# A change to a kernel

A Trainium2 kernel in Tile. Each change is traced through the code before it is run; then its result is given, and at the end why.

## The inputs

From the reference program:

~~~python
D_MODEL = 1024
BATCH = 1
SEQ = 256
DEPTH = 2
MEM_LEN = 256
CHUNK = 64
Q_BLOCK = 128
ROPE_THETA = 10000.0
EPS = 1e-6
NEG_BIG = -1e30
DIFF_HEADS = 8
DIFF_HD = 64
DIFF_VD = 2 * DIFF_HD
DIFF_W = DIFF_HEADS * DIFF_VD
LRU_W = D_MODEL
LRU_BLOCKS = 8
LRU_BW = LRU_W // LRU_BLOCKS
CONV_W = 4
RG_C = 8.0
XATTN_HEADS = 4
XATTN_HD = D_MODEL // XATTN_HEADS
XATTN_W = XATTN_HEADS * XATTN_HD
N_BRANCH = 3
D_FF = 4 * D_MODEL
IN_SPLITS = (
    2 * DIFF_HEADS * DIFF_HD,
    2 * DIFF_HEADS * DIFF_HD,
    DIFF_W,
    LRU_W,
    LRU_W,
    XATTN_W,
    N_BRANCH * D_MODEL,
)
N_IN = sum(IN_SPLITS)
kernel_name = 'hybrid_diffattn_rglru_memxattn_gated'
_drawn_inputs = setup_inputs
def setup_inputs(seed: int = 0) -> dict:
    key = jax.random.key(seed)
    ks = iter(jax.random.split(key, 40))
    f32 = jnp.float32
    def nrm(shape, scale):
        return jax.random.normal(next(ks), shape, f32) * scale
    def gain(shape):
        return 1.0 + 0.05 * jax.random.normal(next(ks), shape, f32)
    x = jax.random.normal(next(ks), (BATCH, SEQ, D_MODEL), f32)
    mem = jax.random.normal(next(ks), (BATCH, MEM_LEN, D_MODEL), f32)
    u = jax.random.uniform(next(ks), (DEPTH, LRU_W), f32, minval=0.9, maxval=0.999)
    a0 = u ** (1.0 / RG_C)
    rg_lambda = jnp.log(a0) - jnp.log1p(-a0)
    return {
        'x': x,
        'mem': mem,
        'norm_mix_pre': gain((DEPTH, D_MODEL)),
        'norm_mix_post': gain((DEPTH, D_MODEL)),
        'norm_mlp_pre': gain((DEPTH, D_MODEL)),
        'norm_mlp_post': gain((DEPTH, D_MODEL)),
        'norm_mem': gain((DEPTH, D_MODEL)),
        'w_in': nrm((DEPTH, D_MODEL, N_IN), D_MODEL ** -0.5),
        'b_gate': nrm((DEPTH, N_BRANCH, D_MODEL), 0.1),
        'lambda_q1': nrm((DEPTH, DIFF_HD), 0.1),
        'lambda_k1': nrm((DEPTH, DIFF_HD), 0.1),
        'lambda_q2': nrm((DEPTH, DIFF_HD), 0.1),
        'lambda_k2': nrm((DEPTH, DIFF_HD), 0.1),
        'diff_subln': gain((DEPTH, DIFF_VD)),
        'conv_w': nrm((DEPTH, CONV_W, LRU_W), CONV_W ** -0.5),
        'conv_b': nrm((DEPTH, LRU_W), 0.02),
        'rg_wa': nrm((DEPTH, LRU_BLOCKS, LRU_BW, LRU_BW), LRU_BW ** -0.5),
        'rg_ba': nrm((DEPTH, LRU_W), 0.1),
        'rg_wi': nrm((DEPTH, LRU_BLOCKS, LRU_BW, LRU_BW), LRU_BW ** -0.5),
        'rg_bi': nrm((DEPTH, LRU_W), 0.1),
        'rg_lambda': rg_lambda,
        'w_kv_mem': nrm((DEPTH, D_MODEL, 2 * XATTN_W), D_MODEL ** -0.5),
        'w_proj_attn': nrm((DEPTH, DIFF_W, D_MODEL), DIFF_W ** -0.5),
        'w_proj_lru': nrm((DEPTH, LRU_W, D_MODEL), LRU_W ** -0.5),
        'w_proj_mem': nrm((DEPTH, XATTN_W, D_MODEL), XATTN_W ** -0.5),
        'w_out': nrm((DEPTH, D_MODEL, D_MODEL), D_MODEL ** -0.5),
        'w_mlp_up': nrm((DEPTH, D_MODEL, D_FF), D_MODEL ** -0.5),
        'w_mlp_down': nrm((DEPTH, D_FF, D_MODEL), D_FF ** -0.5),
    }
def setup_inputs(seed=0):
    import zlib
    import numpy as np
    out = dict(_drawn_inputs(seed))
    spreads = {}
    factors = {'norm_mem': 6.607,
     'lambda_k1': 13.75,
     'rg_ba': 28.264,
     'rg_bi': 13.903,
     'diff_subln': 5.463,
     'conv_b': 4.204,
     'lambda_q2': 8.0,
     'lambda_k2': 8.0,
     'rg_wa': 2.879}
    for name, (base, spread) in spreads.items():
        noise = np.random.default_rng([zlib.crc32(name.encode()), seed]).standard_normal(out[name].shape)
        drawn = base * np.exp(spread * noise) if base else spread * noise
        out[name] = __import__('jax').numpy.asarray(drawn.astype(out[name].dtype))
    for name, factor in factors.items():
        out[name] = (out[name] * factor).astype(out[name].dtype)
    return out
~~~

## The kernel

This version passes the check below. Lines that stand in the diff are not repeated here, as marked.

~~~python
import math
from contextlib import ExitStack
import concourse.bass as bass
import concourse.tile as tile
from concourse import mybir
from concourse._compat import with_exitstack
from concourse.masks import make_identity
F32 = mybir.dt.float32
F32R = mybir.dt.float32r
I32 = mybir.dt.int32
AF = mybir.ActivationFunctionType
ALU = mybir.AluOpType
AX = mybir.AxisListType
DEPTH = 2
D = 1024
S = 256
HEADS = 8
XH = 4
EPS = 1e-6
NEG_BIG = -1e30
# ... lines 21 to 34 stand in the diff
        for j in range(4):
            out += [("g%d" % b, j), (pj, j)]
    out += [("wo", j) for j in range(4)]
    return out
def kv_plan(l):
    return [("mk", j) for j in range(4)] + [("mv", j) for j in range(4)]
def full_plan():
    out = []
    for l in range(DEPTH):
        out += [(l,) + c for c in layer_plan(l)]
        if l + 1 < DEPTH:
            out += [(l + 1,) + c for c in kv_plan(l + 1)[:4]]
        out += [(l, "up", j) for j in range(16)]
        out += [(l, "dn", j) for j in range(16)]
        if l + 1 < DEPTH:
            out += [(l + 1,) + c for c in kv_plan(l + 1)[4:]]
    return out
@with_exitstack
def trunk(ctx, tc, x_in, mem_in, w_in, par_in, lamv_in, post_in, rope_in, out):
    nc = tc.nc
# ... lines 55 to 62 stand in the diff
    ps_sc = ctx.enter_context(tc.tile_pool(name="pssc", bufs=1, space=bass.MemoryType.PSUM))
    ps_at = ctx.enter_context(tc.tile_pool(name="psat", bufs=2, space=bass.MemoryType.PSUM))
    def a8(name, dt=F32):
        return p_a8.tile([128, 2048], dt, tag="a8", name=name)
    def f8(t):
        return t.rearrange("p (k n) -> p k n", k=8)
    def tmp(name, dt=F32):
        return p_tmp.tile([128, 512], dt, tag="tmp", name=name)
    def sm(name, n):
        return p_sm.tile([128, n], F32, tag="sm_" + name, name=name)
    def sc():
        return ps_sc.tile([128, 1024], F32, tag="sc", name="sc")
    def acc():
        return ps_acc.tile([128, 512], F32, tag="acc", name="acc")
    def at():
# ... lines 78 to 90 stand in the diff
        t = a8("mem%d" % l)
        for i in range(2):
            nc.sync.dma_start(out=t[:, i * 1024:(i + 1) * 1024], in_=mem_in[i * 128:(i + 1) * 128, :])
        mem_t[l] = t
    load_mem(0)
    xt = const.tile([128, 2, 1024], F32, name="xt")
    for i in range(2):
        nc.sync.dma_start(out=xt[:, i, :], in_=x_in[i * 128:(i + 1) * 128, :])
    plan = full_plan()
    state = {"dma": 0, "split": 0, "use": 0}
    raw_t, hl_t = {}, {}
    def issue_dma(i):
        if plan[i][1] == "rg":
            t = a8("rgw")
        else:
# ... lines 106 to 143 stand in the diff
            dve.tensor_tensor(lo, src, hi.bitcast(F32), op=ALU.subtract)
# ... lines 145 to 169 stand in the diff
        a = sm("na", n)
        dve.tensor_scalar(v, ss, mul, EPS, op0=ALU.mult, op1=ALU.add)
        dve.tensor_scalar(y.bitcast(I32), v.bitcast(I32), 1, None, op0=ALU.logical_shift_right)
        dve.tensor_scalar(y.bitcast(I32), y.bitcast(I32), -1, 0x5F3759DF, op0=ALU.mult, op1=ALU.add)
        for _ in range(3):
            dve.tensor_tensor(a, y, y, op=ALU.mult)
# ... lines 176 to 226 stand in the diff
        dve.tensor_scalar(nba, par[:, :, P_BA, :], -1.0, None, op0=ALU.mult)
        dve.tensor_scalar(hbi, par[:, :, P_BI, :], 0.5, None, op0=ALU.mult)
        dve.tensor_scalar(hbg, par[:, :, P_BG:P_BG + 3, :], 0.5, None, op0=ALU.mult)
        lm = par[:, :, P_LAM, :]
        e = sm("spe", npar).rearrange("p (l k) -> p l k", l=DEPTH)
        s = sm("sps", npar).rearrange("p (l k) -> p l k", l=DEPTH)
        q = sm("spq", npar).rearrange("p (l k) -> p l k", l=DEPTH)
        o = sm("spo", npar).rearrange("p (l k) -> p l k", l=DEPTH)
        act.activation(out=e, in_=lm, func=AF.Abs)
        act.activation(out=e, in_=e, func=AF.Exp, scale=-1.0)
        dve.tensor_scalar(s, e, 2.0, None, op0=ALU.add)
        dve.reciprocal(s, s)
        dve.tensor_tensor(s, s, e, op=ALU.mult)
        dve.tensor_tensor(q, s, s, op=ALU.mult)
        dve.tensor_scalar(o, q, 1.0 / 13, 1.0 / 11, op0=ALU.mult, op1=ALU.add)
        for d in (9, 7, 5, 3, 1):
            dve.tensor_tensor(o, o, q, op=ALU.mult)
            dve.tensor_scalar(o, o, 1.0 / d, None, op0=ALU.add)
        dve.tensor_tensor(o, o, s, op=ALU.mult)
# ... lines 246 to 252 stand in the diff
        act.activation(out=sv, in_=sv, func=AF.Exp)
        for l in range(DEPTH):
            li = 0.8 - 0.6 * math.exp(-0.3 * l)
            dve.tensor_tensor(lam[:, l:l + 1], sv[:, 2 * l:2 * l + 1], sv[:, 2 * l + 1:2 * l + 2], op=ALU.subtract)
# ... lines 257 to 273 stand in the diff
        mh, ml = mhat.pop(l)
# ... lines 275 to 286 stand in the diff
        kh, kl = (f8(t) for t in kmem.pop(l))
        vh, vl = (t.rearrange("p (t n) -> p t n", t=2) for t in vmem.pop(l))
        yh, yl = ym
        for h in range(XH):
            ps = at()
            for t in range(2):
                o = ps[:, t * 256:(t + 1) * 256]
                ts = slice(t * 128, (t + 1) * 128)
                n = 0
                for k in (2 * h, 2 * h + 1):
                    for a, b in ((qh, kh), (qh, kl), (ql, kh)):
                        pe.matmul(o, a[:, k, ts], b[:, k, :], start=(n == 0), stop=(n == 5))
                        n += 1
            nm = sm("xnm", 2)
            dve.tensor_reduce(nm, ps.rearrange("p (t n) -> p t n", t=2), axis=AX.X, op=ALU.max, negate=True)
            e = tmp("xe")
            s = sm("xs", 2)
            for t in range(2):
                act.activation(out=e[:, t * 256:(t + 1) * 256], in_=ps[:, t * 256:(t + 1) * 256], func=AF.Exp,
                               bias=nm[:, t:t + 1], accum_out=s[:, t:t + 1])
            r = sm("xr", 2)
            dve.reciprocal(r, s)
            for t in range(2):
                dve.tensor_scalar(e[:, t * 256:(t + 1) * 256], e[:, t * 256:(t + 1) * 256], r[:, t:t + 1], None,
                                  op0=ALU.mult)
            yield
            pt = at()
            for m in range(2):
                for t in range(2):
                    pe.transpose(pt[:, m * 256 + t * 128:m * 256 + (t + 1) * 128],
                                 e[:, t * 256 + m * 128:t * 256 + (m + 1) * 128], ident)
            ph, pl = tmp("xph", F32R), tmp("xpl", F32R)
            split_to(ph, pl, pt)
            yield
            po = at()
            for i in range(2):
                o = po[:, i * 256:(i + 1) * 256]
                fs = slice((2 * h + i) * 128, (2 * h + i + 1) * 128)
                n = 0
                for m in range(2):
                    ms = slice(m * 256, (m + 1) * 256)
                    for a, b in ((vh, ph), (vh, pl), (vl, ph)):
                        pe.matmul(o, a[:, m, fs], b[:, ms], start=(n == 0), stop=(n == 5))
                        n += 1
            sl = slice(h * 512, (h + 1) * 512)
            split_to(yh[:, sl], yl[:, sl], po)
            yield
    def conv(l, j, ps, xc):
        for i in range(2):
            f = 2 * j + i
            o = f8(xc)[:, f, :]
            z = ps[:, i * 256:(i + 1) * 256]
            cw = [par[:, l, P_CONV + c, f:f + 1] for c in range(4)]
            act.activation(out=o, in_=z, func=AF.Identity, scale=cw[3], bias=par[:, l, P_CB, f:f + 1])
            for c in (2, 1, 0):
                d = 3 - c
# ... lines 343 to 369 stand in the diff
            for i in range(2):
                f = 2 * j + i
                pe.matmul(pi[:, i * 256:(i + 1) * 256], wv[:, 1, f, :], xv[:, f, :], start=True, stop=True)
            for i in range(2):
# ... lines 374 to 393 stand in the diff
        yield
        yh, yl = yl_
        for j in range(4):
            sl = slice(j * 512, (j + 1) * 512)
            dve.scalar_tensor_tensor(xc[:, sl], xc[:, sl], 0.5, g2[:, sl], op0=ALU.mult, op1=ALU.mult)
            split_to(yh[:, sl], yl[:, sl], xc[:, sl])
            yield
    def rope_T(which, n, t, ps, dst):
        cs = rope[:, t, 2 * which, :].unsqueeze(1).to_broadcast([128, 8, 64])
        sn = rope[:, t, 2 * which + 1, :]
        z = ps.rearrange("p (g d) -> p g d", g=8)
        m1, m2 = tmp("rp1"), tmp("rp2")
        v1, v2 = (m.rearrange("p (g d) -> p g d", g=8) for m in (m1, m2))
        dve.tensor_tensor(v1, z, cs, op=ALU.mult)
        dve.tensor_tensor(v2[:, :, 0:32], z[:, :, 32:64], sn[:, 0:32].unsqueeze(1).to_broadcast([128, 8, 32]), op=ALU.mult)
        dve.tensor_tensor(v2[:, :, 32:64], z[:, :, 0:32], sn[:, 32:64].unsqueeze(1).to_broadcast([128, 8, 32]), op=ALU.mult)
        dve.tensor_tensor(m1, m1, m2, op=ALU.add)
        pt = at()
        for i in range(4):
            pe.transpose(pt[:, i * 128:(i + 1) * 128], m1[:, i * 128:(i + 1) * 128], ident)
        act.copy(f8(dst)[:, 4 * n:4 * n + 4, t * 128:(t + 1) * 128], pt.rearrange("p (h t) -> p h t", h=4))
    def attn(l, qT, kT, va, ya):
        qv, kv = f8(qT), f8(kT)
        vv = va.rearrange("p (t n) -> p t n", t=2)
        yh, yl = (f8(t) for t in ya)
        for g in range(2):
            pts = []
            for h in range(4 * g, 4 * g + 4):
                pb = []
                ps = sc().rearrange("p (c n) -> p c n", c=2)
                for b in range(2):
                    nk = 128 * (b + 1)
                    sv = ps[:, :, 128 * b:128 * b + nk]
                    for c in range(2):
                        cs = slice(64 * c, 64 * c + 64)
                        pe.matmul(sv[:, c, :], qv[cs, h, b * 128:(b + 1) * 128], kv[cs, h, 0:nk],
                                  start=True, stop=True)
                    dve.memset(sv[0:64, :, nk - 64:nk], NEG_BIG)
                    nm = sm("anm", 2)
                    dve.tensor_reduce(nm, sv, axis=AX.X, op=ALU.max, negate=True)
                    e = tmp("ae")
                    ss = sm("as", 2)
                    for c in range(2):
                        act.activation(out=e[:, c * nk:(c + 1) * nk], in_=sv[:, c, :], func=AF.Exp,
                                       bias=nm[:, c:c + 1], accum_out=ss[:, c:c + 1])
                    r = sm("ar", 2)
                    dve.reciprocal(r, ss)
                    dve.tensor_scalar(e[:, nk:2 * nk], e[:, nk:2 * nk], r[:, 1:2], lam[:, l:l + 1], op0=ALU.mult,
                                      op1=ALU.mult)
                    dve.scalar_tensor_tensor(e[:, 0:nk], e[:, 0:nk], r[:, 0:1], e[:, nk:2 * nk], op0=ALU.mult,
                                             op1=ALU.subtract)
                    pb.append(e)
                    yield
                pt = at()
# ... lines 448 to 454 stand in the diff
            for b in range(2):
                po = at()
                for i in range(4):
                    h = 4 * g + i
                    o = po[:, i * 128:(i + 1) * 128]
                    hs = slice(h * 128, (h + 1) * 128)
                    for m in range(b + 1):
                        c0 = 128 * (b + m)
                        pe.matmul(o, pts[i][:, c0:c0 + 128], vv[:, m, hs], start=(m == 0), stop=(m == b))
                sq = tmp("asq")
                act.activation(out=sq, in_=po, func=AF.Square)
                ss = sm("ass", 4)
                dve.tensor_reduce(ss, sq.rearrange("p (h d) -> p h d", h=4), axis=AX.X, op=ALU.add)
                r = rsqrt(ss, 4, 1.0 / 128)
                o = tmp("ao")
                dve.tensor_tensor(o.rearrange("p (h d) -> p h d", h=4), po.rearrange("p (h d) -> p h d", h=4),
                                  r.unsqueeze(2).to_broadcast([128, 4, 128]), op=ALU.mult)
                yield
                pt = at()
                for i in range(4):
                    pe.transpose(pt[:, i * 128:(i + 1) * 128], o[:, i * 128:(i + 1) * 128], ident)
# ... lines 476 to 483 stand in the diff
    for l in range(DEPTH):
        if l > 0:
# ... lines 486 to 553 stand in the diff
                    dve.scalar_tensor_tensor(th, th, 1.0, ps, op0=ALU.add, op1=ALU.mult)
# ... lines 555 to 599 stand in the diff
    w = np.empty((len(plan), 128, 2048), np.float32)
# ... lines 601 to 607 stand in the diff
        if nm == "rg":
            for c, key in enumerate(("rg_wa", "rg_wi")):
                w[i, :, c * 1024:(c + 1) * 1024] = inp[key][l].transpose(1, 0, 2).reshape(128, 1024)
        elif nm in ("q", "k", "v"):
            w[i] = tok_chunk(inp["w_in"][l], W_IN_COLS[nm] + 512 * (j // 2), 512 * (j % 2))
        elif nm in W_IN_COLS:
            w[i] = feat_chunk(inp["w_in"][l], W_IN_COLS[nm] + 256 * j)
        elif nm == "mk":
            w[i] = feat_chunk(inp["w_kv_mem"][l], 256 * j)
        elif nm == "mv":
            w[i] = tok_chunk(inp["w_kv_mem"][l], 1024 + 512 * (j // 2), 512 * (j % 2))
        elif nm in proj:
            w[i] = feat_chunk(inp[proj[nm]][l], 256 * j)
        else:
            m = inp[tok[nm]][l]
            nk = m.shape[0] // 512
            w[i] = tok_chunk(m, 512 * (j // nk), 512 * (j % nk))
    par = np.empty((128, DEPTH * NVEC * 8 + DEPTH), np.float32)
    for l in range(DEPTH):
        vec = [inp["norm_mix_pre"][l], inp["norm_mlp_pre"][l], inp["norm_mem"][l]]
        vec += [inp["conv_w"][l, c] for c in range(4)]
        vec += [inp["conv_b"][l], inp["rg_ba"][l], inp["rg_bi"][l], inp["rg_lambda"][l]]
        vec += [inp["b_gate"][l, b] for b in range(3)]
        for v, a in enumerate(vec):
            c0 = (l * NVEC + v) * 8
            par[:, c0:c0 + 8] = a.reshape(8, 128).T
        par[:, DEPTH * NVEC * 8 + l] = inp["diff_subln"][l]
    lamv = np.stack([np.stack([inp[k][l] for k in ("lambda_q1", "lambda_q2", "lambda_k1", "lambda_k2")])
                     for l in range(DEPTH)]).astype(np.float32)
    post = np.stack([inp[k][l] for l in range(DEPTH) for k in ("norm_mix_post", "norm_mlp_post")])
    pos = np.arange(S, dtype=np.float32)
    inv = (1.0 / (np.float32(10000.0) ** (np.arange(32, dtype=np.float32) / np.float32(32)))).astype(np.float32)
    ang = (pos[:, None] * inv[None, :]).astype(np.float32)
    c, s = np.cos(ang), np.sin(ang)
    kc, ks = np.concatenate([c, c], 1), np.concatenate([-s, s], 1)
    tab = np.stack([kc * 0.125, ks * 0.125, kc, ks], 1).astype(np.float32)
    rope = np.ascontiguousarray(tab.reshape(2, 128, 4, 64).transpose(1, 0, 2, 3))
    return {
        "x": np.ascontiguousarray(inp["x"][0]),
        "mem": np.ascontiguousarray(inp["mem"][0]),
        "w": w,
        "par": par,
        "lamv": lamv,
        "post": np.ascontiguousarray(post),
        "rope": rope,
    }
def kernel(**inputs):
    import numpy as _np
    import concourse.bacc as _bacc
    import concourse.tile as _tile
    from concourse import mybir as _mybir
    from concourse.bass_utils import run_bass_kernel_spmd as _run
    arrays = pack(_np, {k: _np.asarray(v) for k, v in inputs.items()})
    nc = _bacc.Bacc("TRN2", target_bir_lowering=False, num_devices=1)
    args, feed = [], {}
    for name, a in arrays.items():
        feed["in_" + name] = a
        args.append(nc.dram_tensor("in_" + name, a.shape, _mybir.dt.from_np(a.dtype), kind="ExternalInput").ap())
    args.append(nc.dram_tensor("out_0", (S, D), F32, kind="ExternalOutput").ap())
    with _tile.TileContext(nc) as tc:
        trunk(tc, *args)
    r = _run(nc, [feed], core_ids=[0])
    return r.results[0]["out_0"].reshape(1, S, D)
~~~

## The check

Each version is built for the chip and then run in the instruction-level simulator with its race detector on. The run must end, and the outputs must be finite and agree with the reference within bounds. A version can fail by a data race, a semaphore race, a deadlock, NaN or inf, wrong values, a read of memory that it has not written, or a refusal by the build. The simulator fills memory that was never written with NaN and refuses most reads of bytes that still belong to an earlier tile. Tile gives a tile its slot at its first write; tiles of one tag take their slots in the order in which the code first writes them, while other ready work may be reordered; a deadlock over slots is found when the kernel is built.

## Change 1, to the kernel above

~~~diff
--- before.py
+++ after.py
@@ -21,14 +21,15 @@
 RG_C = 8.0
 P_MIX, P_MLP, P_MEM, P_CONV, P_CB, P_BA, P_BI, P_LAM, P_BG = 0, 1, 2, 3, 7, 8, 9, 10, 11
 NVEC = 14
+AHEAD = 4
 def layer_plan(l):
     out = []
     if l == 0:
         out += kv_plan(0)
+    out += [("x", j) for j in range(4)]
+    out += [("rg", 0)]
     out += [("xq", j) for j in range(4)]
-    out += [("x", j) for j in range(4)]
     out += [("y", j) for j in range(4)]
-    out += [("rg", 0)]
     for nm in "qkv":
         out += [(nm, j) for j in range(4)]
     for b, pj in ((2, "pm"), (1, "pl"), (0, "pa")):
@@ -55,8 +56,8 @@
     act, dve, pe, pool = nc.scalar, nc.vector, nc.tensor, nc.gpsimd
     const = ctx.enter_context(tc.tile_pool(name="const", bufs=1))
     p_raw = ctx.enter_context(tc.tile_pool(name="raw", bufs=3))
-    p_hl = ctx.enter_context(tc.tile_pool(name="hl", bufs=2))
-    p_a8 = ctx.enter_context(tc.tile_pool(name="a8", bufs=14))
+    p_hl = ctx.enter_context(tc.tile_pool(name="hl", bufs=5))
+    p_a8 = ctx.enter_context(tc.tile_pool(name="a8", bufs=13))
     p_tmp = ctx.enter_context(tc.tile_pool(name="tmp", bufs=6))
     p_sm = ctx.enter_context(tc.tile_pool(name="sm", bufs=4))
     ps_acc = ctx.enter_context(tc.tile_pool(name="psacc", bufs=4, space=bass.MemoryType.PSUM))
@@ -78,13 +79,15 @@
         return ps_at.tile([128, 512], F32, tag="at", name="at")
     ident = const.tile([128, 128], F32, name="ident")
     make_identity(nc, ident)
+    ones = const.tile([128, 128], F32, name="ones")
+    dve.memset(ones, 1.0)
     par = const.tile([128, DEPTH, NVEC, 8], F32, name="par")
     act.dma_start(out=par, in_=par_in[:, 0:DEPTH * NVEC * 8].rearrange("p (l v k) -> p l v k", l=DEPTH, v=NVEC))
     subln = const.tile([128, DEPTH], F32, name="subln")
     act.dma_start(out=subln, in_=par_in[:, DEPTH * NVEC * 8:DEPTH * NVEC * 8 + DEPTH])
     rope = const.tile([128, 2, 4, 64], F32, name="rope")
     act.dma_start(out=rope, in_=rope_in)
-    lamv = const.tile([128, DEPTH, 4, 64], F32, name="lamv")
+    lamv = tmp("lamv").rearrange("p (l c d) -> p l c d", l=DEPTH, c=4)
     act.dma_start(out=lamv, in_=lamv_in.partition_broadcast(128))
     mem_t = {}
     def load_mem(l):
@@ -106,38 +109,39 @@
             t = p_raw.tile([128, 2048], F32, tag="raw", name="raw")
         nc.sync.dma_start(out=t, in_=w_in[i])
         raw_t[i] = t
-    def issue_split(i):
+    def issue_split(u):
+        i, half = divmod(u, 2)
         if plan[i][1] == "rg":
-            hl_t[i] = raw_t.pop(i)
+            hl_t[u] = raw_t[i]
             return
-        r = raw_t.pop(i)
-        h = p_hl.tile([128, 2048], F32R, tag="wh", name="wh")
-        lo = p_hl.tile([128, 2048], F32R, tag="wl", name="wl")
+        r = raw_t[i][:, half * 1024:(half + 1) * 1024]
+        h = p_hl.tile([128, 1024], F32R, tag="wh", name="wh")
+        lo = p_hl.tile([128, 1024], F32R, tag="wl", name="wl")
         act.copy(h, r)
         dve.tensor_tensor(lo, r, h.bitcast(F32), op=ALU.subtract)
-        hl_t[i] = (h, lo)
-    def weights(l, name, j):
-        i = state["use"]
-        assert plan[i] == (l, name, j), (plan[i], (l, name, j))
+        hl_t[u] = (h, lo)
+    def weights(l, name, j, half):
+        u = state["use"]
+        i = u // 2
+        assert plan[i] == (l, name, j) and u % 2 == half, (plan[i], (l, name, j, half))
         while state["dma"] < min(i + 4, len(plan)):
             issue_dma(state["dma"])
             state["dma"] += 1
-        while state["split"] < min(i + 2, len(plan)):
+        while state["split"] < min(u + AHEAD, 2 * len(plan)):
             issue_split(state["split"])
             state["split"] += 1
         state["use"] += 1
-        return hl_t.pop(i)
-    side = []
-    def pump(n):
-        while n > 0 and side:
+        return hl_t.pop(u)
+    def pump(q, n):
+        while n > 0 and q:
             try:
-                next(side[0])
+                next(q[0])
                 n -= 1
             except StopIteration:
-                side.pop(0)
-    def flush():
-        while side:
-            pump(1)
+                q.pop(0)
+    def flush(q):
+        while q:
+            pump(q, 1)
     def split_to(hi, lo, src, scale=None):
         if scale is None:
             act.copy(hi, src)
@@ -145,25 +149,25 @@
         else:
             act.activation(out=hi, in_=src, func=AF.Copy, scale=scale)
             dve.scalar_tensor_tensor(lo, src, scale, hi.bitcast(F32), op0=ALU.mult, op1=ALU.subtract)
-    def mm_feat(ps, w, a):
-        wh, wl = (f8(t) for t in w)
+    def mm_feat(ps, key, a):
         ah, al = (f8(t) for t in a)
         for j in range(2):
+            wh, wl = (f8(t) for t in weights(*key, j))
             o = ps[:, j * 256:(j + 1) * 256]
             for k in range(8):
-                sl = slice(j * 128, (j + 1) * 128)
-                pe.matmul(o, wh[:, k, sl], ah[:, k, :], start=(k == 0), stop=False)
-                pe.matmul(o, wh[:, k, sl], al[:, k, :], start=False, stop=False)
-                pe.matmul(o, wl[:, k, sl], ah[:, k, :], start=False, stop=(k == 7))
-    def mm_tok(pss, w, a_of, first, last):
-        wh, wl = (t.rearrange("p (k n) -> p k n", k=4) for t in w)
-        for t in range(2):
-            for k in range(4):
-                ah, al = a_of(k)
+                pe.matmul(o, wh[:, k, :], ah[:, k, :], start=(k == 0), stop=False)
+                pe.matmul(o, wh[:, k, :], al[:, k, :], start=False, stop=False)
+                pe.matmul(o, wl[:, k, :], ah[:, k, :], start=False, stop=(k == 7))
+    def mm_tok(pss, key, a_of, first, last):
+        for half in range(2):
+            wh, wl = (t.rearrange("p (k n) -> p k n", k=2) for t in weights(*key, half))
+            for t in range(2):
                 sl = slice(t * 128, (t + 1) * 128)
-                pe.matmul(pss[t], ah[:, sl], wh[:, k, :], start=(first and k == 0), stop=False)
-                pe.matmul(pss[t], ah[:, sl], wl[:, k, :], start=False, stop=False)
-                pe.matmul(pss[t], al[:, sl], wh[:, k, :], start=False, stop=(last and k == 3))
+                for k in range(2):
+                    ah, al = a_of(2 * half + k)
+                    pe.matmul(pss[t], ah[:, sl], wh[:, k, :], start=(first and half == 0 and k == 0), stop=False)
+                    pe.matmul(pss[t], ah[:, sl], wl[:, k, :], start=False, stop=False)
+                    pe.matmul(pss[t], al[:, sl], wh[:, k, :], start=False, stop=(last and half == 1 and k == 1))
     def rsqrt(ss, n, mul):
         v = sm("nv", n)
         y = sm("ny", n)
@@ -176,51 +180,67 @@
             dve.scalar_tensor_tensor(a, a, -0.5, v, op0=ALU.mult, op1=ALU.mult)
             dve.scalar_tensor_tensor(y, a, 1.5, y, op0=ALU.add, op1=ALU.mult)
         return y
-    def prenorm(src, gain, name):
+    def transposed(src, gain, name):
         h = a8(name + "h", F32R)
         lo = a8(name + "l", F32R)
-        hat = a8(name + "x").rearrange("p (t n) -> p t n", t=2)
-        ss = sm("ss", 2)
-        for t in range(2):
-            act.activation(out=hat[:, t, :], in_=src[:, t, :], func=AF.Square, accum_out=ss[:, t:t + 1])
-        r = rsqrt(ss, 2, 1.0 / D)
-        for t in range(2):
-            if t == 0:
-                dve.tensor_scalar(hat[:, t, :], src[:, t, :], r[:, t:t + 1], None, op0=ALU.mult)
-            else:
-                act.activation(out=hat[:, t, :], in_=src[:, t, :], func=AF.Copy, scale=r[:, t:t + 1])
         for j in range(4):
             ps = at()
             for i in range(2):
                 for t in range(2):
                     f = 2 * j + i
-                    pe.transpose(ps[:, i * 256 + t * 128:i * 256 + (t + 1) * 128], hat[:, t, f * 128:(f + 1) * 128], ident)
+                    pe.transpose(ps[:, i * 256 + t * 128:i * 256 + (t + 1) * 128], src[:, t, f * 128:(f + 1) * 128], ident)
             for i in range(2):
                 f = 2 * j + i
                 split_to(f8(h)[:, f, :], f8(lo)[:, f, :], ps[:, i * 256:(i + 1) * 256], gain[:, f:f + 1])
         return h, lo
-    def postnorm(l, which, banks):
+    def rms(src, junk):
+        ss = sm("ss", 2)
+        for t in range(2):
+            act.activation(out=junk[:, t, :], in_=src[:, t, :], func=AF.Square, accum_out=ss[:, t:t + 1])
+        return rsqrt(ss, 2, 1.0 / D)
+    def prenorm(src, gain, name):
+        hat = a8(name + "x").rearrange("p (t n) -> p t n", t=2)
+        r = rms(src, hat)
+        dve.tensor_scalar(hat[:, 0, :], src[:, 0, :], r[:, 0:1], None, op0=ALU.mult)
+        act.activation(out=hat[:, 1, :], in_=src[:, 1, :], func=AF.Copy, scale=r[:, 1:2])
+        return transposed(hat, gain, name)
+    def row_of(r, row):
+        ps = at()
+        for t in range(2):
+            dg = p_sm.tile([128, 128], F32, tag="diag", name="diag", bufs=1)
+            dve.tensor_scalar(dg, ident, r[:, t:t + 1], None, op0=ALU.mult)
+            pe.matmul(ps[:, t * 128:(t + 1) * 128], ones, dg, start=True, stop=True)
+        act.copy(row, ps[:, 0:256])
+    def rows2(row):
+        return row.unsqueeze(1).to_broadcast([128, 2, 256])
+    def two(ap):
+        return ap.rearrange("p (i n) -> p i n", i=2)
+    def post_begin(l, which):
         gb = a8("gb")[:, 0:1024]
         act.dma_start(out=gb, in_=post_in[2 * l + which].partition_broadcast(128))
-        ss4 = sm("ss4", 4)
-        for n in range(2):
-            for t in range(2):
-                j = tmp("junk")
-                act.activation(out=j, in_=banks[n][t], func=AF.Square, accum_out=ss4[:, 2 * n + t:2 * n + t + 1])
+        return gb, sm("ss4", 4), a8("yg").rearrange("p (n t m) -> p n t m", n=2, t=2)
+    def post_half(st, n, pss):
+        gb, ss4, yg = st
+        for t in range(2):
+            j = tmp("junk")
+            act.activation(out=j, in_=pss[t], func=AF.Square, accum_out=ss4[:, 2 * n + t:2 * n + t + 1])
+            dve.tensor_tensor(yg[:, n, t, :], pss[t], gb[:, n * 512:(n + 1) * 512], op=ALU.mult)
+    def post_end(st):
+        gb, ss4, yg = st
         ss = sm("ssp", 2)
         dve.tensor_tensor(ss, ss4[:, 0:2], ss4[:, 2:4], op=ALU.add)
         r = rsqrt(ss, 2, 1.0 / D)
-        for t in range(2):
-            for n in range(2):
+        for n in range(2):
+            for t in range(2):
                 sl = slice(n * 512, (n + 1) * 512)
-                y = tmp("pn")
-                dve.scalar_tensor_tensor(y, banks[n][t], r[:, t:t + 1], gb[:, sl], op0=ALU.mult, op1=ALU.mult)
-                dve.tensor_tensor(xt[:, t, sl], xt[:, t, sl], y, op=ALU.add)
+                dve.scalar_tensor_tensor(xt[:, t, sl], yg[:, n, t, :], r[:, t:t + 1], xt[:, t, sl], op0=ALU.mult,
+                                         op1=ALU.add)
     npar = DEPTH * 8
     nba = const.tile([128, DEPTH, 8], F32, name="nba")
     hbi = const.tile([128, DEPTH, 8], F32, name="hbi")
     hbg = const.tile([128, DEPTH, 3, 8], F32, name="hbg")
     csp = const.tile([128, DEPTH, 8], F32, name="csp")
+    ncsp = const.tile([128, DEPTH, 8], F32, name="ncsp")
     sgain = const.tile([128, DEPTH], F32, name="sgain")
     lam = const.tile([128, DEPTH], F32, name="lam")
     def params():
@@ -246,7 +266,8 @@
         dve.tensor_scalar(e, lm, -1.0, 0.0, op0=ALU.mult, op1=ALU.max)
         dve.scalar_tensor_tensor(o, o, 2.0, e, op0=ALU.mult, op1=ALU.add)
         dve.tensor_scalar(csp, o, RG_C, None, op0=ALU.mult)
-        pr = const.tile([128, DEPTH, 2, 64], F32, name="lampr")
+        dve.tensor_scalar(ncsp, o, -RG_C, None, op0=ALU.mult)
+        pr = tmp("lampr")[:, 0:DEPTH * 128].rearrange("p (l c d) -> p l c d", l=DEPTH, c=2)
         dve.tensor_tensor(pr, lamv[:, :, 0:2, :], lamv[:, :, 2:4, :], op=ALU.mult)
         sv = sm("lams", DEPTH * 2)
         dve.tensor_reduce(sv, pr.rearrange("p l c d -> p (l c) d"), axis=AX.X, op=ALU.add)
@@ -257,17 +278,22 @@
             dve.tensor_scalar(lam[:, l:l + 1], lam[:, l:l + 1], li, None, op0=ALU.add)
             dve.tensor_scalar(sgain[:, l:l + 1], subln[:, l:l + 1], 1.0 - li, None, op0=ALU.mult)
     kmem, vmem, mhat = {}, {}, {}
-    def mem_norm(l):
-        mhat[l] = prenorm(mem_t.pop(l).rearrange("p (t n) -> p t n", t=2), par[:, l, P_MEM, :], "mh")
+    mrow = const.tile([128, 256], F32, name="mrow")
+    mr = const.tile([128, 2], F32, name="mr")
+    def mem_rms():
+        dve.tensor_copy(mr, rms(mem_t[0].rearrange("p (t n) -> p t n", t=2), a8("mj").rearrange("p (t n) -> p t n", t=2)))
+        row_of(mr, mrow)
+    def mem_transposed(l):
+        mhat[l] = transposed(mem_t[l].rearrange("p (t n) -> p t n", t=2), par[:, l, P_MEM, :], "mh")
     def mem_keys(l):
         kh, kl = a8("kh", F32R), a8("kl", F32R)
         for j in range(4):
-            w = weights(l, "mk", j)
             ps = acc()
-            mm_feat(ps, w, mhat[l])
+            mm_feat(ps, (l, "mk", j), mhat[l])
             sl = slice(j * 512, (j + 1) * 512)
-            split_to(kh[:, sl], kl[:, sl], ps)
-            pump(2)
+            k = tmp("k")
+            dve.tensor_tensor(two(k), two(ps), rows2(mrow), op=ALU.mult)
+            split_to(kh[:, sl], kl[:, sl], k)
         kmem[l] = (kh, kl)
     def mem_values(l):
         vh, vl = (a8(n, F32R) for n in ("vh", "vl"))
@@ -275,12 +301,10 @@
         for n in range(2):
             pss = [acc(), acc()]
             for c in range(2):
-                w = weights(l, "mv", 2 * n + c)
-                mm_tok(pss, w, lambda k: (f8(mh)[:, 4 * c + k, :], f8(ml)[:, 4 * c + k, :]), c == 0, c == 1)
-                pump(2)
+                mm_tok(pss, (l, "mv", 2 * n + c), lambda k: (f8(mh)[:, 4 * c + k, :], f8(ml)[:, 4 * c + k, :]), c == 0, c == 1)
             for t in range(2):
                 sl = slice(t * 1024 + n * 512, t * 1024 + (n + 1) * 512)
-                split_to(vh[:, sl], vl[:, sl], pss[t])
+                split_to(vh[:, sl], vl[:, sl], pss[t], mr[:, t:t + 1])
         vmem[l] = (vh, vl)
     def xattn(l, xq, ym):
         qh, ql = (f8(t) for t in xq)
@@ -343,27 +367,28 @@
                 dve.scalar_tensor_tensor(o[:, d:], z[:, 0:S - d], cw[c], o[:, d:], op0=ALU.mult, op1=ALU.add)
     def gelu2(ps, g):
         q = tmp("gq")
-        act.activation(out=q, in_=ps, func=AF.Square)
-        dve.tensor_scalar(q, q, 0.044715, 1.0, op0=ALU.mult, op1=ALU.add)
-        dve.tensor_tensor(q, q, ps, op=ALU.mult)
+        act.activation(out=q, in_=ps, func=AF.Square, scale=math.sqrt(0.044715))
+        dve.scalar_tensor_tensor(q, q, 1.0, ps, op0=ALU.add, op1=ALU.mult)
         act.activation(out=q, in_=q, func=AF.Tanh, scale=math.sqrt(2.0 / math.pi))
         dve.scalar_tensor_tensor(g, q, 1.0, ps, op0=ALU.add, op1=ALU.mult)
     def lru(l, xc, rgw, g2, yl_):
         wv = rgw.rearrange("p (c n d) -> p c n d", c=2, n=8)
         xv = f8(xc)
-        ev, av, tv = a8("lE"), a8("lA"), a8("lT")
+        av, tv = a8("lA"), a8("lT")
         for j in range(4):
             sl = slice(j * 512, (j + 1) * 512)
-            e, a, ti, xs = ev[:, sl], av[:, sl], tv[:, sl], xc[:, sl]
+            a, ti, xs = av[:, sl], tv[:, sl], xc[:, sl]
+            e = tmp("lE")
             pr = at()
             for i in range(2):
                 f = 2 * j + i
                 pe.matmul(pr[:, i * 256:(i + 1) * 256], wv[:, 0, f, :], xv[:, f, :], start=True, stop=True)
             for i in range(2):
                 f = 2 * j + i
-                act.activation(out=f8(ev)[:, f, :], in_=pr[:, i * 256:(i + 1) * 256], func=AF.Exp, scale=-1.0,
-                               bias=nba[:, l, f:f + 1])
-            dve.tensor_scalar(e, e, 1.0, None, op0=ALU.add)
+                act.activation(out=e[:, i * 256:(i + 1) * 256], in_=pr[:, i * 256:(i + 1) * 256], func=AF.Exp,
+                               scale=-1.0, bias=nba[:, l, f:f + 1])
+            act.add(e, e, 1.0)
+            yield
             dve.reciprocal(e, e)
             yield
             pi = at()
@@ -374,20 +399,22 @@
                 f = 2 * j + i
                 act.activation(out=f8(tv)[:, f, :], in_=pi[:, i * 256:(i + 1) * 256], func=AF.Tanh, scale=0.5,
                                bias=hbi[:, l, f:f + 1])
-                dve.tensor_scalar(f8(ev)[:, f, :], f8(ev)[:, f, :], csp[:, l, f:f + 1], None, op0=ALU.mult)
             dve.scalar_tensor_tensor(ti, ti, 1.0, xs, op0=ALU.add, op1=ALU.mult)
             yield
-            act.activation(out=a, in_=e, func=AF.Exp, scale=-1.0)
-            act.activation(out=e, in_=e, func=AF.Tanh)
+            for i in range(2):
+                f = 2 * j + i
+                ei = e[:, i * 256:(i + 1) * 256]
+                act.activation(out=f8(av)[:, f, :], in_=ei, func=AF.Exp, scale=ncsp[:, l, f:f + 1])
+                act.activation(out=ei, in_=ei, func=AF.Tanh, scale=csp[:, l, f:f + 1])
             q = tmp("lq")
-            dve.tensor_tensor(q, a, a, op=ALU.mult)
-            dve.scalar_tensor_tensor(e, q, 1.0, e, op0=ALU.add, op1=ALU.mult)
-            yield
-        act.activation(out=ev, in_=ev, func=AF.Sqrt, scale=0.25)
+            act.activation(out=q, in_=a, func=AF.Square)
+            dve.scalar_tensor_tensor(xs, q, 1.0, e, op0=ALU.add, op1=ALU.mult)
+            yield
+        act.activation(out=xc, in_=xc, func=AF.Sqrt, scale=0.25)
         yield
         for j in range(4):
             sl = slice(j * 512, (j + 1) * 512)
-            dve.tensor_tensor(tv[:, sl], tv[:, sl], ev[:, sl], op=ALU.mult)
+            dve.tensor_tensor(tv[:, sl], tv[:, sl], xc[:, sl], op=ALU.mult)
         dve.memset(f8(av)[:, :, 0:1], 0.0)
         yield
         dve.tensor_tensor_scan(xc, av, tv, 0.0, op0=ALU.mult, op1=ALU.add)
@@ -448,7 +475,7 @@
                 pe.transpose(pt[:, 0:128], pb[0][:, 0:128], ident)
                 pe.transpose(pt[:, 128:256], pb[1][:, 0:128], ident)
                 pe.transpose(pt[:, 256:384], pb[1][:, 128:256], ident)
-                p = p_tmp.tile([128, 384], F32, tag="pT", name="pT")
+                p = p_tmp.tile([128, 384], F32, tag="pT", name="pT", bufs=5)
                 act.copy(p, pt[:, 0:384])
                 pts.append(p)
                 yield
@@ -476,8 +503,9 @@
                 split_to(yh[:, 4 * g:4 * g + 4, b * 128:(b + 1) * 128], yl[:, 4 * g:4 * g + 4, b * 128:(b + 1) * 128],
                          pt.rearrange("p (h t) -> p h t", h=4), sgain[:, l:l + 1])
                 yield
+    mem_transposed(0)
+    mem_rms()
     params()
-    mem_norm(0)
     mem_keys(0)
     hx = prenorm(xt, par[:, 0, P_MIX, :], "h")
     mem_values(0)
@@ -486,68 +514,67 @@
             hx = prenorm(xt, par[:, l, P_MIX, :], "h")
             mem_values(l)
         hh, hl = hx
+        xc = a8("xc")
+        for j in range(4):
+            ps = acc()
+            mm_feat(ps, (l, "x", j), hx)
+            conv(l, j, ps, xc)
+        weights(l, "rg", 0, 0)
+        rgw = weights(l, "rg", 0, 1)
+        g2 = a8("g2")
+        ylr = (a8("ylh", F32R), a8("yll", F32R))
+        s_lru = [lru(l, xc, rgw, g2, ylr)]
         xq = (a8("xqh", F32R), a8("xql", F32R))
         for j in range(4):
-            w = weights(l, "xq", j)
             ps = acc()
-            mm_feat(ps, w, hx)
+            mm_feat(ps, (l, "xq", j), hx)
             sl = slice(j * 512, (j + 1) * 512)
             split_to(xq[0][:, sl], xq[1][:, sl], ps, (D // XH) ** -0.5)
-        ym = (a8("ymh", F32R), a8("yml", F32R))
-        side.append(xattn(l, xq, ym))
-        xc = a8("xc")
-        for j in range(4):
-            w = weights(l, "x", j)
+            pump(s_lru, 1)
+        ym = xq
+        s_x = [xattn(l, xq, ym)]
+        for j in range(4):
             ps = acc()
-            mm_feat(ps, w, hx)
-            conv(l, j, ps, xc)
-            pump(2)
-        g2 = a8("g2")
-        for j in range(4):
-            w = weights(l, "y", j)
-            ps = acc()
-            mm_feat(ps, w, hx)
+            mm_feat(ps, (l, "y", j), hx)
             gelu2(ps, g2[:, j * 512:(j + 1) * 512])
-            pump(2)
-        flush()
-        rgw = weights(l, "rg", 0)
-        ylr = (a8("ylh", F32R), a8("yll", F32R))
-        side.append(lru(l, xc, rgw, g2, ylr))
+            pump(s_lru, 1)
+            pump(s_x, 1)
         qT, kT, va = a8("qT"), a8("kT"), a8("va")
         for which, nm in enumerate("qkv"):
             for n in range(2):
                 pss = [acc(), acc()]
                 for c in range(2):
-                    w = weights(l, nm, 2 * n + c)
-                    mm_tok(pss, w, lambda k: (f8(hh)[:, 4 * c + k, :], f8(hl)[:, 4 * c + k, :]), c == 0, c == 1)
-                    pump(2)
+                    mm_tok(pss, (l, nm, 2 * n + c), lambda k: (f8(hh)[:, 4 * c + k, :], f8(hl)[:, 4 * c + k, :]), c == 0, c == 1)
+                    pump(s_lru, 1)
+                    pump(s_x, 1)
                 for t in range(2):
                     if nm == "v":
                         act.copy(va[:, t * 1024 + n * 512:t * 1024 + (n + 1) * 512], pss[t])
                     else:
                         rope_T(which, n, t, pss[t], (qT, kT)[which])
-        flush()
+        flush(s_x)
         ya = (a8("yah", F32R), a8("yal", F32R))
-        side.append(attn(l, qT, kT, va, ya))
+        s_a = [attn(l, qT, kT, va, ya)]
         mg = a8("mg")
-        mh, ml = a8("mgh", F32R), a8("mgl", F32R)
         for b, pj, yb in ((2, "pm", ym), (1, "pl", ylr), (0, "pa", ya)):
+            if b == 1:
+                flush(s_lru)
             if b == 0:
-                flush()
+                flush(s_a)
+                mh, ml = a8("mgh", F32R), a8("mgl", F32R)
             for j in range(4):
                 sl = slice(j * 512, (j + 1) * 512)
-                w = weights(l, "g%d" % b, j)
                 ps = acc()
-                mm_feat(ps, w, hx)
+                mm_feat(ps, (l, "g%d" % b, j), hx)
                 th = tmp("th")
                 for i in range(2):
                     f = 2 * j + i
                     act.activation(out=th[:, i * 256:(i + 1) * 256], in_=ps[:, i * 256:(i + 1) * 256], func=AF.Tanh,
                                    scale=0.5, bias=hbg[:, l, b, f:f + 1])
-                pump(2)
-                w = weights(l, pj, j)
+                pump(s_lru, 1)
+                pump(s_a, 2)
                 ps = acc()
-                mm_feat(ps, w, yb)
+                mm_feat(ps, (l, pj, j), yb)
                 if b == 2:
                     dve.scalar_tensor_tensor(mg[:, sl], th, 1.0, ps, op0=ALU.add, op1=ALU.mult)
                 else:
@@ -555,45 +582,46 @@
                     dve.tensor_tensor(mg[:, sl], mg[:, sl], th, op=ALU.add)
                 if b == 0:
                     split_to(mh[:, sl], ml[:, sl], mg[:, sl], 0.5)
-                pump(2)
-        banks = []
+                pump(s_lru, 1)
+                pump(s_a, 2)
+        st = post_begin(l, 0)
         for n in range(2):
             pss = [acc(), acc()]
             for c in range(2):
-                w = weights(l, "wo", 2 * n + c)
-                mm_tok(pss, w, lambda k: (f8(mh)[:, 4 * c + k, :], f8(ml)[:, 4 * c + k, :]), c == 0, c == 1)
-            banks.append(pss)
+                mm_tok(pss, (l, "wo", 2 * n + c), lambda k: (f8(mh)[:, 4 * c + k, :], f8(ml)[:, 4 * c + k, :]), c == 0, c == 1)
+            post_half(st, n, pss)
+        post_end(st)
+        hx = transposed(xt, par[:, l, P_MLP, :], "h")
+        hrow = p_sm.tile([128, 256], F32, tag="hrow", name="hrow", bufs=1)
+        row_of(rms(xt, a8("xj").rearrange("p (t n) -> p t n", t=2)), hrow)
         if l + 1 < DEPTH:
             load_mem(l + 1)
-            mem_norm(l + 1)
-        postnorm(l, 0, banks)
-        hx = prenorm(xt, par[:, l, P_MLP, :], "h")
-        if l + 1 < DEPTH:
+            mem_transposed(l + 1)
             mem_keys(l + 1)
         sqs = [(a8("sqh", F32R), a8("sql", F32R)) for _ in range(4)]
         for j in range(16):
-            w = weights(l, "up", j)
             ps = acc()
-            mm_feat(ps, w, hx)
+            mm_feat(ps, (l, "up", j), hx)
             r = tmp("r")
-            act.activation(out=r, in_=ps, func=AF.Relu)
-            dve.scalar_tensor_tensor(r, ps, 0.0, r, op0=ALU.max, op1=ALU.mult)
+            dve.scalar_tensor_tensor(two(r), two(ps), 0.0, rows2(hrow), op0=ALU.max, op1=ALU.mult)
+            act.activation(out=r, in_=r, func=AF.Square)
             sl = slice((j % 4) * 512, (j % 4 + 1) * 512)
             split_to(sqs[j // 4][0][:, sl], sqs[j // 4][1][:, sl], r)
-        banks = []
+        st = post_begin(l, 1)
         for n in range(2):
             pss = [acc(), acc()]
             for c in range(8):
-                w = weights(l, "dn", 8 * n + c)
                 def a_of(k):
                     f = 4 * c + k
                     h, lo = sqs[f // 8]
                     return f8(h)[:, f % 8, :], f8(lo)[:, f % 8, :]
-                mm_tok(pss, w, a_of, c == 0, c == 7)
-            banks.append(pss)
-        postnorm(l, 1, banks)
-    for t in range(2):
-        nc.sync.dma_start(out=out[t * 128:(t + 1) * 128, :], in_=xt[:, t, :])
+                mm_tok(pss, (l, "dn", 8 * n + c), a_of, c == 0, c == 7)
+            post_half(st, n, pss)
+        post_end(st)
+    for n in range(2):
+        for t in range(2):
+            sl = slice(n * 512, (n + 1) * 512)
+            nc.sync.dma_start(out=out[t * 128:(t + 1) * 128, sl], in_=xt[:, t, sl])
 W_IN_COLS = {"q": 0, "k": 1024, "v": 2048, "x": 3072, "y": 4096, "xq": 5120, "g0": 6144, "g1": 7168, "g2": 8192}
 def pack(np, inp):
     plan = full_plan()
@@ -601,7 +629,7 @@
     proj = {"pm": "w_proj_mem", "pl": "w_proj_lru", "pa": "w_proj_attn", "up": "w_mlp_up"}
     tok = {"wo": "w_out", "dn": "w_mlp_down"}
     def feat_chunk(m, c0):
-        return m[:, c0:c0 + 256].reshape(8, 128, 256).transpose(1, 0, 2).reshape(128, 2048)
+        return m[:, c0:c0 + 256].reshape(8, 128, 2, 128).transpose(1, 2, 0, 3).reshape(128, 2048)
     def tok_chunk(m, c0, k0):
         return m[k0:k0 + 512, c0:c0 + 512].reshape(4, 128, 512).transpose(1, 0, 2).reshape(128, 2048)
     for i, (l, nm, j) in enumerate(plan):
~~~

### Trace

1. Hunks in order.
- Plan: x, rg, xq, y, q, k, v, gates; `AHEAD = 4`.
- Pools: `hl` 5 bufs of half chunks, `a8` 14 to 13, `pT` 5, new `diag`, `hrow`.
- New `ones`; `lamv`, `lampr` move to tag tmp.
- Weights split per 1024-column half; `mm_feat`, `mm_tok` fetch halves; `feat_chunk` repacked.
- `pump`/`flush` take separate queues.
- `prenorm` split into `transposed` and `rms`; `row_of`; post-norm via `yg`.
- `ncsp`, `mrow`, `mr`: memory rms applied after the projections.
- `gelu2` refolded; `lru` keeps `e` in tmp and writes into `xc`.
- Main loop: `ym = xq`, interleaving of lru, xattn, attn; MLP norm via `hrow`; output in four DMAs.

2. Weight layouts. `feat_chunk` gives (p, j, k, c), so half j viewed with k=8 is [128, 8, 128] for columns j·128. `tok_chunk` is (p, k4, 512); half h holds k = 2h, 2h+1, matched by `a_of(2 * half + k)`. Start falls on half 0, k 0, for each `pss[t]`, and each has its own bank. `weights` at u splits up to u+3: four tiles live per tag against 5 bufs. Splits reach chunk i+2, DMAs are issued to i+3. A raw slot waits only on splits of earlier chunks. Consistent.

3. Rescaling. Keys: feature-major, memory token on the free dim, `mrow[p, t*128+c] = r[c, t]` from `ones`ᵀ·diag(r). Values: token on partition, scale `mr[:, t]`. The rms of mem does not depend on the layer. MLP: relu(ps)·r squared equals relu(r·ps)², r > 0. `ym = xq`: head h reads features 2h, 2h+1 and then writes columns h·512..(h+1)·512, the same features; later heads read others. These agree with the earlier arithmetic.

4. When is `g2` read? `lru` yields 4 times per j (16), then after Sqrt (17), after the memset (18), after the scan (19, if the unprinted lines add none), then the g2 stage. Pumps: 4 in xq, 4 in y, 12 in qkv = 20. `g2[:, 0:512]` is read at next 20, long after the y loop wrote it. Closed.

5. Range in the gate. `act.activation(out=e..., func=AF.Exp, scale=-1.0, bias=nba)` is unchanged in value. rg_ba has std about 2.8, the matmul term a few more; exp overflows near 88. No inf expected. `Exp(ncsp·e)` has a non-positive argument; Sqrt input (a²+1)·tanh(csp·e) is non-negative.

6. Does tag a8 fit in 13 slots? Layer 0 first writes.
- Prologue: mem0, mhh, mhl, mj, kh, kl, hx, hh, hl, vh, vl; mem0, hx, mhh, mhl release after their readers, mj after its writes.
- `rg` is plan index 12; its DMA is issued at `weights` with i=9 (x chunk 1), after `xc`'s first write in conv 0.
- Live after x loop: kh, kl, vh, vl, hh, hl, xc, rgw = 8.
- xq j=0: xqh, xql = 10. lru next 3 (xq j=2) writes lT = 11; next 4 writes lA = 12.
- y j=0: g2 = 13. All slots are held.
- Next first write: qT in `rope_T`, after q, n=0, c=1.

7. Who can release a slot before qT? Counts at that point: lru nexts 4+4+2 = 10; xattn nexts 4+2 = 6, i.e. heads 0 and 1. `rgw` is last read by the `pi` matmul of j=3 at next 15; kh, kl by head 3's scores at xattn next 10. None of those instructions comes before qT's write in code. The question is whether they can be scheduled ahead of it, given that same-tag first writes keep code order and other work may move.

8. Can `rgw` release without qT? It needs `pr` of j=3 (next 13) and `pi` of j=3 (next 15), both `at()` tiles with 2 bufs. Pump positions: q n0 gives nexts 9, 10; q n1 gives 11, 12; k n0 gives 13, 14; k n1 gives 15, 16. Code order of `at` first writes after lru next 10 and xattn next 6: rope(q,0,t0) `pt` A, rope(q,0,t1) `pt` B, then in q n1 c0 lru next 11's `pi` (j=2) C. A is released only after `act.copy(f8(dst)[...], pt...)`, which is qT's first write and needs an a8 slot. B's transposes take the second `at` slot; B's reader also writes qT. C is written after A and B and needs one of their slots. So C waits on qT's slot, and `pr`/`pi` of j=3 come after C. `rgw` cannot release.

9. The other twelve, each tested.
- kh, kl: head 2 and 3 scores go into `ps = at()` at xattn nexts 7 and 10, after A and B in code. Blocked.
- vh, vl, xqh, xql: read by heads 2, 3 through `at` tiles, and xq serves as `ym` in the gate loop. Blocked.
- hh, hl: read through the last gate chunk, whose `acc` tiles follow; the matmuls behind are many and their consumers need later a8 and tmp slots. Read by `g0` chunks at the end, whose accumulators come in tag order after `pa`-preceding tiles and v's `pss`, which need `va`, an a8 tile after qT. Blocked.
- xc, lA, lT: need lru j=2, 3, behind C.
- g2: read at next 20 onward, after the scan.
No tile can free a slot, so the cycle is qT slot → release of one of 13 → `at` slot → A or B release → qT write.

10. Recount of the 13, since the margin is one. Names: kh, kl, vh, vl, hh, hl, xc, rgw, xqh, xql, lT, lA, g2: thirteen. `hx` (the hat tile) is gone after its transposes; ylh, yll are not yet written. lT's first write is the Tanh at next 3, lA's the Exp at next 4, both inside the xq loop. `issue_dma` prints `t = a8("rgw")` for rg. The unprinted lines 275 to 286 and 374 to 393 are mostly covered by the diff, and could only add tiles. qT is the fourteenth. In the passing order kmem, vmem were finished by `flush()` before qT, with 14 slots; that flush now comes after the qkv loop.

11. Space, checked since it would be met earlier. Per partition: a8 13·8192 = 106496; raw 24576; hl 2·5·4096 = 40960; tmp 12288; pT 7680; xt 8192; rope 2048; ident, ones 1024; par 896; mrow 1024; hrow 1024; diag 512; sum 206720. Small const tiles: subln, nba, hbi, csp, ncsp, sgain, lam, mr, hbg, about 500 bytes. sm tags: about 19 tags × 4 bufs × 32–64 bytes, about 3 KiB. Total near 210300 against about 212992. The passing version sums to 114688+24576+32768+12288+9216+8192+2048+512+896+2048+1024 = 208256 plus the same small tiles. The new one is 1.5 KiB lower. It fits. PSUM stays 4+2+2 banks.

12. Remaining places, briefly. tmp: `lamv` is read in `params` before six more tmp tiles need it. `act.add(e, e, 1.0)` uses a constant that may need support in the builder; nothing printed decides that. New DVE operands take at most one PSUM input.

13. Weighing. Arithmetic and layouts hold. The a8 tag holds 13 live tiles when qT needs its slot, and every release lies behind an `at` tile that waits on qT's write. This holds on every schedule and is met at build. A refusal over `act.add` is possible but unsupported. Forecast: a slot deadlock found when the kernel is built.

Verdict before the run: it deadlocks (chance of passing: 6 in 100).

### Result

The version deadlocked.

~~~text
DeadlockException: Deadlock detected!
Tile qT_1589 (needed by I-1705, InstTensorCopy from kernel.py::441) is waiting for a slot of tag 'a8' of pool 'a8' (bufs=13); all of that tag's slots are held by g2_970, hh_511, hl_512, kh_218, kl_219, lA_1036, lT_1037, rgw_768, vh_549, vl_550, xc_699, xqh_973, xql_974.
Tile at_1754 (needed by I-1755, InstMatmult from kernel.py::397) is waiting for a slot of tag 'at' (without tag= or offset=, a tile's tag is its name) of pool 'psat' (bufs=2); all of that tag's slots are held by at_1700, at_1712.
Tile acc_1997 (needed by I-2005, InstMatmult from kernel.py::168) is waiting for a slot of tag 'acc' (without tag= or offset=, a tile's tag is its name) of pool 'psacc' (bufs=4); all of that tag's slots are held by acc_1718, acc_1719, acc_1857, acc_1858.
Tile wh_2050 (needed by I-2052, InstTensorCopy from kernel.py::120) is waiting for a slot of tag 'wh' (without tag= or offset=, a tile's tag is its name) of pool 'hl' (bufs=5); all of that tag's slots are held by wh_1877, wh_1917, wh_1933, wh_2001, wh_2017.
Tile raw_2130 (needed by I-2131, InstDMACopy from kernel.py::110) is waiting for a slot of tag 'raw' (without tag= or offset=, a tile's tag is its name) of pool 'raw' (bufs=3); all of that tag's slots are held by raw_1915, raw_1999, raw_2048.
If the tiles on a line above must be live at the same time, raise bufs= for their tag or give some of them another tag.
  line 695, in kernel: with _tile.TileContext(nc) as tc:
~~~

## Trying a fix

Steps 6 to 10 found this fault. The `a8` line lists thirteen holders, `kh_218` and `kl_219` among them, and `qT_1589` waits; `at_1754` waits behind `at_1700` and `at_1712`, whose readers write qT. The repair needs head 3's scores (xattn next 10) ahead of qT's first write, where only 6 nexts have run. Two per y chunk supply 8, and q n=0 two more, with the interleaving and 13 slots kept.

~~~diff
--- before.py
+++ after.py
@@ -539,5 +539,5 @@
             gelu2(ps, g2[:, j * 512:(j + 1) * 512])
             pump(s_lru, 1)
-            pump(s_x, 1)
+            pump(s_x, 2)
         qT, kT, va = a8("qT"), a8("kT"), a8("va")
         for which, nm in enumerate("qkv"):
~~~

At qT's write kh and kl have had their last read, so qT is the twelfth live tile and kT the thirteenth. Next 12 comes in q n=1 and frees vh and vl before va. The risk is the layer 0 MLP: six tiles plus eight sq tiles make 14, and later gb and yg do. There the up matmuls can finish through acc and tmp, and the dn matmuls through acc, without the waiting write. A pass is likely; no space is added. Chance of passing: 82 in 100.

The patched version passed the check.

The run confirms that one more `s_x` step per y chunk removes the cycle with 13 slots; the patched version was not run on a chip. It cures the fault, and gives up part of the spread of `xattn` over the qkv loop: 4 steps remain there, not 8. "kT the thirteenth" is false: next 12 lets vh and vl go before `kT` too, so kT is the eleventh. The layer 0 MLP stays tight.

## Why change 1 failed

A tile needs a free slot of its tag at its first write, and same-tag first writes keep code order; the rule comes from the check's description. A full tag can move on only if some holder's last access can run without the blocked write. Before the change, `flush()` finished `xattn` before `qT` was written, and the tag had 14 slots.

On a chip. The build stops while the instructions are being ordered, so no program exists and nothing reaches a chip.

The trace in hindsight. Steps 6 to 9 decided it. Step 11's sums hold on a recount: 206720 against 208256, a gap of 1536 bytes; only "the same small tiles" is loose, since `ncsp` and `mr` are new. Steps 4 and 10 speak of unprinted lines without need: lines 275 to 286 and 374 to 393 stand whole in the diff, and the `yield` after the scan is printed right below them, so the counts hold. Step 12's doubt on `act.add(e, e, 1.0)` is settled for this check: the patched version keeps that line and passed.

To carry over. When a change lowers a tag's `bufs` or moves a generator's flush later, list the tiles live at each first write of that tag. If the tag is full, check whether the last accesses of some holder can all run without the blocked write, and without a slot of any other tag that is released only after it.
